# A change to a kernel

A Trainium2 kernel in raw Bass. Each change is traced through the code before it is run; then its result is given, and at the end why.

## The inputs

From the reference program:

~~~python
D_MODEL = 1024
BATCH = 1
SEQ = 256
DEPTH = 2
GRID_W = 64
HEAD_DIM = 64
A_Q_HEADS = 8
A_KV_HEADS = 2
A_GROUP = A_Q_HEADS // A_KV_HEADS
B_HEADS = 4
B_V_DIM = 2 * HEAD_DIM
A_WIDTH = A_Q_HEADS * HEAD_DIM
B_WIDTH = B_HEADS * B_V_DIM
A_Q_COLS = A_Q_HEADS * HEAD_DIM
A_KV_COLS = A_KV_HEADS * HEAD_DIM
B_QK_COLS = 2 * B_HEADS * HEAD_DIM
B_V_COLS = B_HEADS * B_V_DIM
IN_COLS = A_Q_COLS + 2 * A_KV_COLS + 2 * B_QK_COLS + B_V_COLS
N_BRANCH = 2
D_FF = 2816
Q_BLOCK = 128
ROPE_THETA = 10000.0
ROPE_AXIS_DIM = HEAD_DIM // 2
N_ADA = 9
EPS = 1e-6
CTX_LEN = 256
MIX_HALF = D_MODEL // 2
RET_HEADS = 4
RET_DV = MIX_HALF // RET_HEADS
RET_DK = RET_DV // 2
RET_DECAY_BASE = 5
GLA_HEADS = 4
GLA_DV = MIX_HALF // GLA_HEADS
GLA_DK = GLA_DV // 2
GLA_GATE_RANK = 16
GLA_GATE_TAU = 16.0
SCAN_CHUNK = 64
RET_QK = RET_HEADS * RET_DK
RET_V = RET_HEADS * RET_DV
GLA_QK = GLA_HEADS * GLA_DK
GLA_V = GLA_HEADS * GLA_DV
ATT_HEAD_DIM = 64
ATT_Q_HEADS = D_MODEL // ATT_HEAD_DIM
def setup_inputs(seed=0):
    out = dict(first_inputs(seed))
    for name, value in second_inputs(seed + 1).items():
        if name != "x":
            out[name + "_2"] = value
    return out
def setup_inputs(seed=0):
    import zlib
    import numpy as np
    out = dict(_drawn_inputs(seed))
    spreads = {}
    factors = {'ada_b': 4.479,
     'norm_g': 7.278,
     'qk_g': 8.0,
     'lam_p': 8.0,
     'subln_g': 8.0,
     'b_gate': 24.742,
     'final_g': 2.777,
     'ev_gla_gk_b_2': 8.0,
     'ev_gla_norm_g_2': 91.068,
     'od_sink_2': 34.157,
     'ev_ret_theta_2': 6.468}
    for name, (base, spread) in spreads.items():
        noise = np.random.default_rng([zlib.crc32(name.encode()), seed]).standard_normal(out[name].shape)
        drawn = base * np.exp(spread * noise) if base else spread * noise
        out[name] = __import__('jax').numpy.asarray(drawn.astype(out[name].dtype))
    for name, factor in factors.items():
        out[name] = (out[name] * factor).astype(out[name].dtype)
    return out
~~~

## The kernel

This version passes the check below. Parts that the changes do not touch are left out, as marked.

~~~python
from contextlib import ExitStack
import numpy as np
import concourse.bass as bass
from concourse import mybir
F32 = mybir.dt.float32
F32R = mybir.dt.float32r
ALU = mybir.AluOpType
ACT = mybir.ActivationFunctionType
AX_X = mybir.AxisListType.X
P = 128
T = 256
D = 1024
KB = D // P
# ... lines 14 to 24 left out
def shape_constants():
    i = np.arange(P)
    t = np.arange(T)
    ident = np.eye(P)
# ... lines 29 to 71 left out
        self.sem, self.name, self.book, self.count = sem, name, book, 0
# ... lines 73 to 80 left out
    def at(self, key):
        if self.book["known"]:
            return self.book[self.name, key]
        return 1
def program(nc, A, out_ap, book):
    ctx = ExitStack()
    with ctx:
        def sb(name, shape, dt=F32):
            return ctx.enter_context(nc.sbuf_tensor(name, shape, dt))
        def sem(name):
            return ctx.enter_context(nc.semaphore(name))
# ... lines 92 to 100 left out
        hid = sb("hid", [P, 3, 2, T])
        resx = sb("resx", [P, KB, T])
        resc = sb("resc", [P, KB, T])
        nraw = sb("nraw", [P, KB, T])
# ... lines 105 to 107 left out
        pcol = sb("pcol", [P, 512])
        cact = sb("cact", [P, 3, KB])
# ... lines 110 to 112 left out
        R = ctx.enter_context(nc.psum_tensor("R", [P, 4, 512], F32))
# ... lines 114 to 117 left out
        ident, ones = K("ident"), K("ones")
# ... lines 119 to 122 left out
        def part(at, blocks, width=T):
            return arena[:, at * 256:at * 256 + blocks * width].rearrange("p (b t) -> p b t", b=blocks)
        rows, row_at, nrow = [], {}, 0
        def add_rows(name, ap, r):
            nonlocal nrow
            row_at[name] = nrow
            done = 0
            while done < r:
                g, o = (nrow + done) // P, (nrow + done) % P
                k = min(r - done, P - o)
                rows.append((g, o, k, 0, P, ap[done:done + k, :]))
                done += k
            nrow += r
# ... lines 136 to 144 stand in the diff
                r = nrow
                for half in range(2):
                    rows.append((r // P, r % P, 1, 64 * half, 64, A["qk_g"][l, i:i + 1, :]))
                row_at["qk_g", l, i] = r
                nrow += 1
        add_rows("subln_g", A["subln_g"], 2)
        add_rows("b_gate", flat(A["b_gate"], "l d"), 32)
        add_rows("final_g", A["final_g"].rearrange("(r c) -> r c", c=P), 8)
        add_rows("gla_g", A["ev_gla_norm_g_2"], 1)
        add_rows("ada_b", flat(A["ada_b"], "l d"), 144)
        add_rows("b_mod", flat(A["b_mod_2"], "l d"), 96)
        add_rows("ln_g", flat(A["ln_g_2"], "l i d"), 32)
        add_rows("ln_b", flat(A["ln_b_2"], "l i d"), 32)
        groups = (nrow + P - 1) // P
        assert groups * P <= 512
        def pc(name, k=0, n=1):
            a = row_at[name] + k
            return pcol[:, a:a + n]
# ... lines 163 to 173 left out
        stat = ecol[:, 80:160]
        def ada(l, v):
            return (A["ada_w"], l, v, 0, row_at["ada_b"] + 72 * l + 8 * v, ("ada", l, v))
        def wmod(l, v, which):
            return (A["w_mod_2"], l, v, which, row_at["b_mod"] + 48 * l + 8 * v, ("mod", l, v, which))
        MODS = {
# ... lines 180 to 186 left out
            "evx": ([wmod(1, 0, 2), wmod(1, 1, 2)], []),
# ... lines 188 to 190 left out
        for phase in MODS:
            mod_first[phase] = m
            for v in MODS[phase][0] + MODS[phase][1]:
                mod_col[v[5]] = m
                m += 1
        NMOD = m
        def mc(key, k=0, n=1):
            a = mod_col[key] * KB + k
# ... lines 199 to 205 stand in the diff
                  ("odc", 2), ("odx", 6), ("odo", 4), ("M1", 32)]
        first, n = {}, 0
        for name, k in PHASES:
# ... lines 209 to 215 left out
        ff0 = {name: i for i, name in enumerate(("F0", "F1", "F2", "F3", "Mc", "M0", "M1"))}
# ... lines 217 to 219 left out
        mod_step = sem("mod_step")
        mod_turned = sem("mod_turned")
        mod_taken = sem("mod_taken")
# ... lines 223 to 228 stand in the diff
        out_landed = sem("out_landed")
        pe_out = signal("pe_out")
        act_out = signal("act_out")
        dve_out = signal("dve_out")
# ... lines 233 to 237 left out
        hidp = hid[:].rearrange("p s f t -> p (s f) t")
        words = lambda ap: ap.rearrange("p b t -> p (b t)")
        rstd = hid[:, 2, 1, :]
        EVEN = {
# ... lines 242 to 252 left out
            "sp": [words(part(4 + 2 * i, 2)).rearrange("p (c e) -> p c e", c=4) for i in range(2)],
# ... lines 254 to 258 left out
            "vtok": part(24, 4), "p": [part(28 + 4 * i, 2, 512) for i in range(2)],
            "pt": [part(36 + 4 * i, 4) for i in range(2)],
        }
        one_block = lambda at: part(at, 1)[:, 0, :]
        beside_even = (part(24, 8), one_block(45), one_block(46), Y[:, 2, 0:T], Y[:, 3, 0:T])
        beside_mlp = (part(0, 8), one_block(8), one_block(9), R[:, 1, 0:T], R[:, 1, T:2 * T])
        STATS = {"n6": beside_even, "lc0": beside_even, "lx0": beside_mlp, "lc1": beside_mlp,
                 "lx2": (nraw[:], one_block(8), one_block(9), R[:, 1, 0:T], R[:, 0, 0:T]),
                 "lx1": (part(24, 8), one_block(32), one_block(33), Y[:, 2, 0:T], Y[:, 3, 0:T])}
        alone = (nraw[:], rstd, hid[:, 2, 0, :], R[:, 1, 0:T], R[:, 0, 0:T])
        stats_of = lambda key: STATS.get(key, alone)
        EVEN_ORDER = (0, 1, 2, 3, 4, 5, 6, 7, 10, 11, 8, 9)
        MLP_LN = {"Mc": ("lx0", resx), "M0": ("lc1", resc)}
        EVEN_LN = {"c": ("n6", resx), "x": ("lc0", resc)}
        block = ctx.enter_context(nc.Block())
        @block.sync
        def _(sp):
            sp.wait_ge(dve_out.sem, dve_out.at("rows_clear0"))
            for g, o, k, c0, w, src in rows:
                sp.dma_start(arena[o:o + k, g * P + c0:g * P + c0 + w], src).then_inc(param_landed, 16)
            small = arena[0:1, 1024:1024 + 16 + 8 + 512]
            sp.dma_start(small[:, 0:16], A["od_sink_2"]).then_inc(param_landed, 16)
            sp.dma_start(small[:, 16:24], A["ev_ret_theta_2"].rearrange("a b c -> a (b c)")).then_inc(param_landed, 16)
            sp.dma_start(small[:, 24:536], A["lam_p"].rearrange("a b c -> (a b c)").rearrange("(a c) -> a c", a=1)).then_inc(param_landed, 16)
            def load(n, src, i=0, shape=(8, 256)):
                if n >= RING or not isinstance(i, int):
                    sp.wait_ge(lo_done, START + n - RING + 1 + 6 * i)
                dst = stage[:, n % RING, :].rearrange("p (a b) -> p a b", a=shape[0])
                sp.dma_start(dst, src).then_inc(chunk_landed[n % RING], 16)
# ... lines 288 to 292 left out
            def table_load(which, after):
                sp.wait_ge(*after)
                a = BASE_W + which * TABLE_W
                sp.dma_start(table[:], A["const"][:, a:a + TABLE_W]).then_inc(table_landed.sem, table_landed.dma(which))
            def ffn(name, l, i):
                n = first[name]
                g, u, d = A["ffn_wg"][l, i], A["ffn_wu"][l, i], A["ffn_wd"][l, i]
                load(n, cols(g, 0))
                load(n + 1, cols(u, 0))
                with sp.Fori(0, BODIES) as b:
# ... lines 303 to 307 left out
            def mlp(name, l):
                n = first[name]
                w1, w2 = A["mlp_w1_2"][l], A["mlp_w2_2"][l]
                load(n, cols(w1, 0))
                with sp.Fori(0, BODIES) as b:
# ... lines 313 to 319 left out
            def mixer(l):
                linear(f"in{l}", A["w_in"][l], 9)
                linear(f"gate{l}", A["w_gate"][l], 8)
                n = first[f"out{l}"]
                for c in range(2):
                    load(n + c, cols(A["w_ba"][l], c, 512), 0, (4, 512))
                for c in range(2):
                    load(n + 2 + c, cols(A["w_bb"][l], c, 512), 0, (4, 512))
                for c in range(4):
                    load(n + 4 + c, cols(A["w_o"][l], c))
            def even_small(which):
                sp.wait_ge(dve_out.sem, dve_out.at(("even_free", which)))
                e = EVEN
                key = lrw_landed
                sp.dma_start(e["lrw"], A["ev_w_in_2"][0].rearrange("(k p) n -> p k n", p=P)[:, :, 3072:3104]).then_inc(key.sem, key.dma((which, 0)))
                sp.dma_start(e["gkw"], A["ev_gla_gk_w_2"][0].rearrange("a r n -> r a n")).then_inc(key.sem, key.dma((which, 1)))
                sp.dma_start(e["gkb"], A["ev_gla_gk_b_2"].rearrange("a b n -> a (b n)")).then_inc(key.sem, key.dma((which, 2)))
            table_load(0, (param_landed, 0))
            ffn("F0", 0, 0)
            mixer(0)
            ffn("F1", 0, 1)
            ffn("F2", 1, 0)
            mixer(1)
            ffn("F3", 1, 1)
            table_load(1, (dve_out.sem, dve_out.at("table_free")))
            ev = A["ev_w_in_2"][0]
# ... lines 346 to 349 left out
            linear("evoc", A["ev_w_out_2"][0], 4)
            even_small("x")
            for c in range(12):
                load(first["evx"] + c, cols(ev, EVEN_ORDER[c]))
            linear("evox", A["ev_w_out_2"][0], 4)
            mlp("Mc", 0)
            mlp("M0", 0)
            linear("odc", A["od_w_qkv_2"][0], 2, 4)
            linear("odx", A["od_w_qkv_2"][0], 6)
            linear("odo", A["od_w_out_2"][0], 4)
            mlp("M1", 1)
            for a in range(2):
                sp.wait_ge(act_out.sem, act_out.at(("out", a)))
                sp.dma_start(out_ap[0, a * P:(a + 1) * P, :], words(part(4 * a, 4))).then_inc(out_landed, 16)
            sp.wait_ge(out_landed, 32)
        @block.gpsimd
        def _(pool):
            def mod_load(m, w, l, v, i=0):
                for q in range(4):
                    c = 4 * m + q
                    if c >= 2:
                        pool.wait_ge(mod_step, 2 * (c - 1) + 8 * i)
                    src = w[l].rearrange("(k p) n -> p k n", p=P)[:, 2 * q:2 * q + 2, bass.ds(v * 1024, 1024)]
                    pool.dma_start(modw[:, c % 2, :].rearrange("p (a b) -> p a b", a=2), src).then_inc(mod_landed[c % 2], 16)
            for phase, (single, loop) in MODS.items():
                m = mod_first[phase]
# ... lines 376 to 382 left out
        def _(pe):
# ... lines 384 to 419 left out
            def down_chunk(n, slot, i, opens, ends=None):
                pe.wait_ge(lo_done, START + n + 1 + 6 * i)
                for d in range(8):
# ... lines 423 to 428 left out
                    if ends in MODS and d == 5:
                        turn_mod(ends, mod_first[ends] + len(MODS[ends][0]) + len(MODS[ends][1]) - 1)
                last.then_inc(chunk_used, 1)
            def ffn(name):
# ... lines 433 to 449 left out
                with pe.Fori(0, BODIES) as b:
                    for j in range(2):
                        up_gate(1 + j, n + 2 + 3 * j, b)
                        up(1 + j, n + 3 + 3 * j, b)
                        if j == 0:
                            turn_mod(name, m, b)
# ... lines 456 to 461 left out
            def mlp(name):
# ... lines 463 to 479 left out
                with pe.Fori(0, BODIES) as b:
                    for j in range(3):
                        up(1 + j, n + 1 + 2 * j, b)
                        if j == 0 and m is not None:
                            turn_mod(name, m, b)
                        down(j, n + 2 + 2 * j, b)
                down(15, n + 31)
            def turn_mod(phase, m, i=0, banks=None):
                banks = R[:, 2:4, :] if banks is None else banks
                pe.wait_ge(mod_step, 8 * (m + 1) + 8 * i)
# ... lines 490 to 496 stand in the diff
                if key == "n6":
                    pe.wait_ge(dve_out.sem, dve_out.at((key, "res", 3)))
                if key in ("lx0", "lc1"):
                    pe.wait_ge(dve_out.sem, dve_out.at((key, "centered", 3)))
                for h in range(4):
                    pe.wait_ge(act_out.sem, act_out.at((key, "sq", h)))
                    for k in range(2 * h, 2 * h + 2):
                        last = mm(out, ones, src[:, k, :], start=k == 0, stop=k == 7, skip_group_check=True)
                last.then_inc(pe_out.sem, pe_out.next((key, "sum")))
            def mean_sums(key, src):
                if key in ("lc0", "lx1"):
                    pe.wait_ge(dve_out.sem, dve_out.at((key, "res", 3)))
                for k in range(8):
                    if k % 2 == 0:
                        pe.wait_ge(dve_out.sem, dve_out.at((key, "res", k // 2)))
                    last = mm(stats_of(key)[3], ones, src[:, k, :], start=k == 0, stop=k == 7, skip_group_check=True)
                last.then_inc(pe_out.sem, pe_out.next((key, "mean")))
            def rms_stat(key):
                column_sums(key)
                if key != "n0":
                    keep_warm(R[:, 1, :], 22)
            def ln_stat(key, res):
                mean_sums(key, res)
                column_sums(key)
                if key != "lx3":
                    keep_warm(R[:, 2, :], 36)
            def transpose(out, src, n=P):
# ... lines 524 to 530 stand in the diff
            pe.wait_ge(x_landed, 32)
            for s, (src, res) in enumerate(((arena[:, 2048:4096], resx), (nraw[:].rearrange("p b t -> p (b t)"), resc))):
                v = src.rearrange("p (a d) -> p a d", a=2)
                for k in range(KB):
                    for a in range(2):
                        last = transpose(Y[:, k // 2, (k % 2) * T + a * P:(k % 2) * T + (a + 1) * P],
                                         v[:, a, k * P:(k + 1) * P])
# ... lines 538 to 548 stand in the diff
                n = first[f"in{l}"]
                proj = part(0, 18)
                first_chunk(n, R[:, 0, :], ("in", l))
                qk_banks = ((0, 2, Y[:, 0, :]), (2, 2, Y[:, 1, :]), (4, 1, R[:, 3, 0:T]))
                for c in range(9):
# ... lines 554 to 557 left out
                    if c == 3:
                        for g, (a, w, bank) in enumerate(qk_banks):
                            pe.wait_ge(act_out.sem, act_out.at(("hsq", l, g)))
                            mm(bank, K("blk"), words(part(18, 5)[:, a:a + w, :]), start=True, stop=True) \
                                .then_inc(pe_out.sem, pe_out.next(("hsum", l, g)))
                    if c == 4:
                        turn_mod(f"in{l}", mod_first[f"in{l}"], banks=Y[:, 2:4, :])
                    if c == 5:
                        for g, (a, w, bank) in enumerate(qk_banks):
# ... lines 567 to 569 left out
                    if c == 7:
                        pe.wait_ge(dve_out.sem, dve_out.at(("roped", l, 2)))
                        for e, sel in enumerate(("sel_even", "sel_odd")):
# ... lines 573 to 575 left out
                pe.wait_ge(act_out.sem, act_out.at(("kdup", l)))
# ... lines 577 to 586 left out
                turned = nraw[:].rearrange("p b t -> p (b t)")
                pt_a = turned[:, 0:1024].rearrange("p (h k q) -> p h k q", h=2, k=2)
                pt_d = turned[:, 1024:1536].rearrange("p (k q) -> p k q", k=2)
                prob = lambda s: (part(41, 2), hid[:, 0, :, :]) if s % 2 == 0 else (hid[:, 1, :, :], hid[:, 2, :, :])
                def scores(s):
                    hp, qt = s // 2, s % 2
                    if s >= 2:
                        pe.wait_ge(act_out.sem, act_out.at(("exp", l, s - 2)))
# ... lines 595 to 633 left out
                for s in range(8):
                    scores(s)
                    if s == 0:
                        pe.wait_ge(act_out.sem, act_out.at(("vtok", l)))
# ... lines 638 to 651 left out
                for c in range(4):
# ... lines 653 to 667 left out
                    if c == 0:
                        pe.wait_ge(act_out.sem, act_out.at(("osq", l)))
# ... lines 670 to 676 left out
            def even(which):
                e = EVEN
                proj, vtok = e["proj"], e["vtok"]
                E = EVEN
# ... lines 681 to 687 left out
                for c in range(12):
# ... lines 689 to 705 left out
                    if c == 2:
                        pe.wait_ge(act_out.sem, act_out.at(("lr", which)))
# ... lines 708 to 714 left out
                if which == "x":
                    pe.wait_ge(mod_taken, mod_first["evx"] + 2)
                pe.wait_ge(drained.sem, drained.at(("ev", which, 11)))
                pe.wait_ge(act_out.sem, act_out.at(("la", which)))
# ... lines 719 to 728 left out
                def decays(u):
                    kind, blk, d = u // 4, (u // 2) % 2, u % 2
                    if kind == 1:
                        pe.wait_ge(dve_out.sem, dve_out.at(("la", which)))
                        if u >= 5:
                            pe.wait_ge(act_out.sem, act_out.at(("ee", which, u - 1)))
# ... lines 735 to 757 left out
                def states(u):
                    kind, blk, b = u // 4, (u // 2) % 2, u % 2
                    pe.wait_ge(drained.sem, drained.at(("ke", which, u)))
                    if u == 0:
                        pe.wait_ge(act_out.sem, act_out.at(("vt", which)))
# ... lines 763 to 796 left out
                def norm_sums(p):
                    pe.wait_ge(act_out.sem, act_out.at(("osq", which, p)))
# ... lines 799 to 816 left out
                pe.wait_ge(act_out.sem, act_out.at(("orstd", which, 2)))
# ... lines 818 to 820 left out
            def odd():
                O = ODD
# ... lines 823 to 835 left out
                for kt in range(4):
                    for f in range(2):
                        src = O["v"][:, f, kt * P:(kt + 1) * P]
                        last = transpose(Y[:, kt // 2, (kt % 2) * T + f * P:(kt % 2) * T + (f + 1) * P], src)
                last.then_inc(pe_out.sem, pe_out.next("odvt"))
                for g in range(5):
# ... lines 842 to 844 left out
                    src = [O["q"][:, 2 * g:2 * g + 2, :]] if g < 4 else [O["k"][:, 0, 0:T], O["k"][:, 1, 0:T]]
# ... lines 846 to 852 left out
                pe.wait_ge(act_out.sem, act_out.at("odvt"))
# ... lines 854 to 856 left out
                pe.wait_ge(act_out.sem, act_out.at("odkdup"))
                def scores(h):
                    r = 64 * (h % 2)
                    if h >= 2:
                        pe.wait_ge(act_out.sem, act_out.at(("odexp", h - 2)))
# ... lines 862 to 917 left out
            for k in range(KB):
                if k % 2 == 0:
                    pe.wait_ge(act_out.sem, act_out.at(("final", "n", k // 2)))
# ... lines 921 to 924 left out
        def _(act):
# ... lines 926 to 931 left out
            def done(ins, key):
                ins.then_inc(act_out.sem, act_out.next(key))
# ... lines 934 to 941 left out
            def gate_act(name, func, j, bank, slot, used, i=0, per=2):
# ... lines 943 to 947 left out
                f(hid[:, slot, :, :].rearrange("p f t -> p (f t)"), bank, func).then_inc(act_done, 1)
            def hidden_hi(name, j, slot, i=0, per=2):
# ... lines 950 to 954 left out
                nc.scalar.copy(hhi[:, slot, :, :], hid[:, slot, :, :]).then_inc(hidhi_done, 1)
            def ffn(name):
# ... lines 957 to 959 left out
                gate_act(name, ACT.Silu, 0, R[:, 0, :], 0, n)
                hidden_hi(name, 0, 0)
                with act.Fori(0, BODIES) as b:
                    for j in range(2):
# ... lines 964 to 966 left out
                        gate_act(name, ACT.Silu, 1 + j, R[:, 0, :], s, n + 2 + 3 * j, b)
# ... lines 968 to 990 left out
                        body(b)
                conv(n + 33)
            def squares(key, src, ready):
                nc.scalar.preload_act_table_set(LN_EXP)
                for h in range(4):
                    if key == "n0":
                        act.wait_ge(act_out.sem, act_out.at(("turned", 1)))
                    else:
                        act.wait_ge(dve_out.sem, dve_out.at(ready(h)))
                    done(f(stats_of(key)[0][:, 2 * h:2 * h + 2, :], src[:, 2 * h:2 * h + 2, :], ACT.Square), (key, "sq", h))
            def inv_root(out, src, n, eps):
                link(f(out, src, ACT.Ln, scale=1.0 / n, bias=eps))
                return f(out, out, ACT.Exp, scale=-0.5)
            def split_hi(key, blocks=KB, at=0, src=None, q=0):
                src = nraw if src is None else src
                for h in range(blocks // 2):
                    act.wait_ge(dve_out.sem, dve_out.at((key, "n", q + h)))
                    done(nc.scalar.copy(xhi[:, at + 2 * h:at + 2 * h + 2, :], src[:, 2 * h:2 * h + 2, :]), (key, "xhi", q + h))
            def root(key, eps):
                act.wait_ge(pe_out.sem, pe_out.at((key, "sum")))
                _, dst, _, _, sums = stats_of(key)
                done(inv_root(dst, sums, D, eps), (key, "rstd"))
            def shifted_hi(target, shift):
                for k in range(KB):
                    if k % 2 == 0:
                        act.wait_ge(dve_out.sem, dve_out.at((target, "n", k // 2)))
                    last = f(xhi[:, k, :], nraw[:, k, :], ACT.Identity, bias=shift(k))
                    if k % 2 == 1:
                        done(last, (target, "xhi", k // 2))
            def rms(key, target, l, i):
                if key != "n0":
                    squares(key, resx, lambda h: (key, "res", h))
                root(key, eps6)
                shifted_hi(target, lambda k: mc(("ada", l, 3 * i), k))
# ... lines 1025 to 1037 stand in the diff
            squares("n0", resx, None)
            conv(0)
            conv(1)
            act.wait_ge(dve_out.sem, dve_out.at("lamdot"))
            done(f(stat[0:1, 0:4], stat[0:1, 0:4], ACT.Exp), "lamexp")
            act.wait_ge(dve_out.sem, dve_out.at("small"))
            link(f(ec("theta"), ec("theta"), ACT.Exp))
            done(f(ec("lg_all"), ec("theta"), ACT.Ln, scale=-1.0, bias=one), "lg")
            def mixer(l):
                n = first[f"in{l}"]
                proj = part(0, 18)
                for c in range(9):
# ... lines 1050 to 1053 left out
                    if c == 2:
                        nc.scalar.preload_act_table_set(LN_EXP)
                        act.wait_ge(drained.sem, drained.at(("in", l, 2)))
                        for g, (a, w) in enumerate(((0, 2), (2, 2), (4, 1))):
                            done(f(part(18, 5)[:, a:a + w, :], proj[:, a:a + w, :], ACT.Square), ("hsq", l, g))
                    if c == 3:
                        for g, (a, w, sums) in enumerate(((0, 2, Y[:, 0, :]), (2, 2, Y[:, 1, :]), (4, 1, R[:, 3, 0:T]))):
# ... lines 1061 to 1070 left out
                prob = lambda s: (part(41, 2), hid[:, 0, :, :]) if s % 2 == 0 else (hid[:, 1, :, :], hid[:, 2, :, :])
                turned = nraw[:].rearrange("p b t -> p (b t)")
                pt_a = turned[:, 0:1024].rearrange("p (h k q) -> p (h k) q", h=2, k=2)
                pt_d = turned[:, 1024:1536].rearrange("p (k q) -> p k q", k=2)
                def exps(s):
# ... lines 1076 to 1078 left out
                    for h in range(2):
                        f(pa[:, h, :], R[:, 2 + s % 2, h * T:(h + 1) * T], ACT.Exp, scale=SCALE,
                          bias=stat[:, o + 4 + h:o + 5 + h], accum_out=stat[:, o + 8 + h:o + 9 + h])
                    for h in range(2):
                        last = f(pd[:, h, :], pd[:, h, :], ACT.Exp, scale=SCALE,
                                 bias=stat[:, o + 6 + h:o + 7 + h], accum_out=stat[:, o + 10 + h:o + 11 + h])
# ... lines 1085 to 1135 left out
            def even(which):
                E = EVEN
# ... lines 1138 to 1140 left out
                def exps(u):
# ... lines 1142 to 1144 left out
                    if kind == 0:
                        src = K("pos_f" if d == 0 else "pos_b")
                        plus, minus = ec("lg", 2 * d + blk, 1), ec("neglg", 2 * d + blk, 1)
                    else:
                        act.wait_ge(pe_out.sem, pe_out.at(("bcum", which, u)))
                        src, plus, minus = R[:, 0, 0:T], 1.0 / 16.0, -1.0 / 16.0
# ... lines 1151 to 1212 left out
            def odd():
                O = ODD
# ... lines 1215 to 1269 left out
            rms("n0", "F0", 0, 0)
# ... lines 1271 to 1292 left out
            ln("lx2", resx)
            shifted_hi("M1", lambda k: ec("shift", k, 1))
            mlp("M1")
            ln("lx3", resx)
            for k in range(KB):
                if k % 2 == 0:
                    act.wait_ge(dve_out.sem, dve_out.at(("final", "n", k // 2)))
                last = f(nraw[:, k, :], resx[:, k, :], ACT.Identity, bias=pc("ln_b", 24 + k))
# ... lines 1301 to 1306 left out
        def _(dve):
# ... lines 1308 to 1313 left out
            def done(ins, key):
                ins.then_inc(dve_out.sem, dve_out.next(key))
# ... lines 1316 to 1322 left out
                v.tensor_tensor(wlo[:, s, :], stage[:, s, :], whi[:, s, :].bitcast(F32), ALU.subtract).then_inc(lo_done, 1)
            def mod_step_op(phase, m, which, t, i=0):
                c = 4 * m + t // 2
                if t % 2 == 0:
# ... lines 1327 to 1335 stand in the diff
                    dve.wait_ge(mod_step, 8 * m + t + 8 * i)
                    v.scalar_tensor_tensor(out=acc, in0=w, scalar=cc, in1=acc, op0=ALU.mult, op1=ALU.add).then_inc(mod_step, 1)
            def mod_single(phase, q, lo, hi):
                for t in range(lo, hi):
                    mod_step_op(phase, mod_first[phase] + q, MODS[phase][0][q][3], t)
# ... lines 1341 to 1344 left out
            def take_mod(m, i=0, banks=None):
                banks = R[:, 2:4, :] if banks is None else banks
                dve.wait_ge(mod_turned, m + 1 + i)
                dst = mcol[:, 8 * m:8 * m + 8] if isinstance(i, int) else mcol[:, bass.ds(8 * i + 8 * m, 8)]
                v.tensor_reduce(dst, banks.rearrange("p a (k n) -> p (a k) n", k=4), AX_X, ALU.add).then_inc(mod_taken, 1)
            def mod_bias(phase, a=0, end=None):
                vectors = MODS[phase][0] + MODS[phase][1]
                end = len(vectors) if end is None else end
                dve.wait_ge(mod_taken, mod_first[phase] + end)
                while a < end:
# ... lines 1355 to 1357 left out
                    m, row = mod_first[phase] + a, vectors[a][4]
                    cols = mcol[:, 8 * m:8 * (m + b - a)]
                    last = v.tensor_tensor(cols, cols, pcol[:, row:row + 8 * (b - a)], ALU.add)
                    a = b
                link(last)
            def gated(name, j, bank, slot, i=0, per=2, used=0):
# ... lines 1364 to 1366 left out
                h = hid[:, slot, :, :].rearrange("p f t -> p (f t)")
                v.tensor_tensor(h, h, h if bank is None else bank, ALU.mult).then_inc(gated_done, 1)
            def hidden_lo(name, j, slot, i=0, per=2):
                dve.wait_ge(hidhi_done, pair0[name] + j + 1 + per * i)
                v.tensor_tensor(hlo[:, slot, :, :], hid[:, slot, :, :], hhi[:, slot, :, :].bitcast(F32), ALU.subtract) \
                    .then_inc(hidden_ready, 1)
            def ffn(name):
# ... lines 1374 to 1376 left out
                mod_single(name, 0, 0, 4)
# ... lines 1378 to 1380 left out
                mod_single(name, 0, 4, 8)
                with dve.Fori(0, BODIES) as b:
                    for j in range(2):
# ... lines 1384 to 1389 left out
                        if j == 0:
                            take_mod(m, b)
# ... lines 1392 to 1467 left out
            def split_lo(key, src=None, at=0, blocks=KB, q=0):
                src = nraw if src is None else src
                for h in range(blocks // 2):
                    dve.wait_ge(act_out.sem, act_out.at((key, "xhi", q + h)))
# ... lines 1472 to 1479 left out
            def take_root(key, eps):
                dve.wait_ge(act_out.sem, act_out.at((key, "rstd")))
# ... lines 1482 to 1484 left out
            def final_norm(key):
                take_root(key, 1e-6)
                for k in range(KB):
                    last = v.scalar_tensor_tensor(out=resx[:, k, :], in0=resx[:, k, :], scalar=pc("final_g", k), in1=stats_of(key)[1],
                                                  op0=ALU.mult, op1=ALU.mult)
                link(last)
            def rms(key, target, l, i):
# ... lines 1492 to 1494 left out
                normal_split(key, target, resx, lambda k: mc(("ada", l, 3 * i), k))
            def normal_split(key, target, res, shift):
                rs = stats_of(key)[1]
                def normal(q):
                    for k in (2 * q, 2 * q + 1):
                        last = v.scalar_tensor_tensor(out=nraw[:, k, :], in0=res[:, k, :], scalar=ec("scale", k, 1), in1=rs,
                                                      op0=ALU.mult, op1=ALU.mult)
                    done(last, (target, "n", q))
                def lo(q):
                    dve.wait_ge(act_out.sem, act_out.at((target, "xhi", q)))
                    for k in (2 * q, 2 * q + 1):
                        last = v.scalar_tensor_tensor(out=xlo[:, k, :], in0=nraw[:, k, :], scalar=shift(k),
# ... lines 1507 to 1549 left out
                if split:
                    split_lo(key)
                else:
                    own((key, "n", 3))
# ... lines 1554 to 1566 stand in the diff
            link(v.tensor_tensor(prod, lam[:, :, 0, :], lam[:, :, 1, :], ALU.mult))
            done(v.tensor_reduce(stat[0:1, 0:4], prod, AX_X, ALU.add), "lamdot")
            dve.wait_ge(pe_out.sem, pe_out.at("small"))
            v.tensor_copy(ec("sink"), R[:, 1, 0:16])
            done(v.tensor_copy(ec("theta"), R[:, 1, 16:24]), "small")
            dve.wait_ge(act_out.sem, act_out.at("lamexp"))
            e = stat[0:1, 0:4].rearrange("p (l a) -> p l a", a=2)
            link(v.tensor_tensor(stat[0:1, 4:6], e[:, :, 1], e[:, :, 0], ALU.subtract))
            for l in range(2):
                lam_init = 0.8 - 0.6 * float(np.exp(-0.3 * l))
                last = v.tensor_scalar(stat[0:1, 4 + l:5 + l], stat[0:1, 4 + l:5 + l], -lam_init, None, ALU.add)
# ... lines 1578 to 1581 left out
            dve.wait_ge(act_out.sem, act_out.at("lg"))
            lg = ec("lg_all").rearrange("p (a h) -> p a h", h=2)
            v.tensor_copy(ec("lg")[0:64, :], lg[0:64, :, 0])
            link(v.tensor_copy(ec("lg")[64:128, :], lg[64:128, :, 1]))
# ... lines 1586 to 1591 stand in the diff
            def ada_residual(name, key, l, i):
                link(v.tensor_scalar(ec("g2x"), mc(("ada", l, 3 * i + 2), 0, 8), 0.5, None, ALU.mult))
                ff_residual(name, key, resx, lambda k: ec("g2x", k, 1), 33)
            def mixer(l):
# ... lines 1596 to 1607 left out
                for c in range(9):
                    conv(n + c + 2)
                    if c == 4:
                        take_mod(m, banks=Y[:, 2:4, :])
                        for g, (a, w, _) in enumerate(qk_banks):
                            dve.wait_ge(act_out.sem, act_out.at(("hrstd", l, g)))
                            gain = pcol[:, row_at["qk_g", l, a // 4]:row_at["qk_g", l, a // 4] + 1]
# ... lines 1615 to 1621 left out
                    for _ in range(steps[c]):
                        mod_single(f"in{l}", t // 8, t % 8, t % 8 + 1)
                        t += 1
                prob = lambda s: (part(41, 2), hid[:, 0, :, :]) if s % 2 == 0 else (hid[:, 1, :, :], hid[:, 2, :, :])
                dist = qk_table
                def maxima(s):
# ... lines 1628 to 1632 left out
                    v.tensor_reduce(stat[:, o:o + 2], R[:, 2 + s % 2, :].rearrange("p (h k) -> p h k", h=2), AX_X, ALU.max)
# ... lines 1634 to 1638 left out
                    link(v.tensor_reduce(stat[:, o + 2:o + 4], pd, AX_X, ALU.max))
                    done(v.tensor_scalar(stat[:, o + 4:o + 8], stat[:, o:o + 4], -SCALE, None, ALU.mult), ("max", l, s))
                def normalise(s):
                    pa, pd = prob(s)
                    o = 20 * (s % 2)
                    dve.wait_ge(act_out.sem, act_out.at(("exp", l, s)))
                    link(v.reciprocal(stat[:, o + 12:o + 16], stat[:, o + 8:o + 12]))
                    link(v.tensor_scalar(stat[:, o + 15:o + 16], stat[:, o + 15:o + 16], ec("neglam", l, 1), None, ALU.mult))
                    v.tensor_scalar(pd[:, 0, :], pd[:, 0, :], stat[:, o + 14:o + 15], None, ALU.mult).then_inc(dve_chain, 1)
                    links[0] += 1
                    for h in range(2):
                        v.tensor_scalar(pa[:, h, :], pa[:, h, :], stat[:, o + 12 + h:o + 13 + h], None, ALU.mult)
                    dve.wait_ge(dve_chain, links[0])
                    done(v.scalar_tensor_tensor(out=pd[:, 0, :], in0=pd[:, 1, :], scalar=stat[:, o + 15:o + 16], in1=pd[:, 0, :],
# ... lines 1653 to 1665 left out
                for c in range(4):
                    conv(n + c + 2)
                    if c == 1:
                        dve.wait_ge(act_out.sem, act_out.at(("orstd", l)))
# ... lines 1670 to 1702 left out
            def even(which, res):
                E = EVEN
# ... lines 1705 to 1708 left out
                for c in range(12):
# ... lines 1710 to 1724 left out
                    if c == 4:
                        dve.wait_ge(act_out.sem, act_out.at(("la", which)))
# ... lines 1727 to 1732 left out
                def decays(u):
                    kind, blk, d, b = u // 4, (u // 2) % 2, u % 2, u % 2
                    q, k = proj[:, 12 * kind + blk, :], proj[:, 12 * kind + 2 + blk, :]
                    dve.wait_ge(act_out.sem, act_out.at(("ee", which, u)))
# ... lines 1737 to 1752 left out
                def scan(u):
                    d, b = u % 2, u % 2
                    sp = E["sp"][b]
# ... lines 1756 to 1771 left out
                def y_out(p):
                    kind, blk = p // 2, p % 2
                    dve.wait_ge(act_out.sem, act_out.at(("orstd", which, p)))
# ... lines 1775 to 1806 left out
            def odd():
                O = ODD
# ... lines 1809 to 1838 left out
                def normalise(h):
                    o = 20 * (h % 2)
                    dve.wait_ge(act_out.sem, act_out.at(("odexp", h)))
# ... lines 1842 to 1920 left out
~~~

## The check

Each version is built for the chip and then run in the instruction-level simulator with its race detector on. The run must end, and the outputs must be finite and agree with the reference within bounds. A version can fail by a data race, a semaphore race, a deadlock, NaN or inf, wrong values, a read of memory that it has not written, or a refusal by the build. The simulator fills memory that was never written with NaN and refuses most reads of bytes that still belong to an earlier tile.

## Change 1, to the kernel above

~~~diff
--- before.py
+++ after.py
@@ -136,9 +136,6 @@
         def flat(ap, pattern):
             return ap.rearrange(pattern + " -> (" + pattern.replace("(", "").replace(")", "") + ")") \
                      .rearrange("(r c) -> r c", c=P)
-        add_rows("c", flat(A["c"], "b d"), 8)
-        add_rows("c_2", flat(A["c_2"], "b d"), 8)
-        add_rows("c_ctx_2", A["c_ctx_2"].rearrange("(r c) -> r c", c=P), 8)
         add_rows("norm_g", flat(A["norm_g"], "l i d"), 48)
         for l in range(2):
             for i in range(2):
@@ -199,7 +196,7 @@
             return mcol[:, a:a + n]
         macc_arena = arena[:, 43 * 256:47 * 256]
         macc_even = hid[:].rearrange("p s f t -> p (s f t)")[:, 0:1024]
-        macc_of = lambda phase: macc_even if phase == "evx" else macc_arena
+        macc_of = lambda phase, m: macc_even if phase == "evx" or m == 1 else macc_arena
         PHASES = [("F0", 33), ("in0", 9), ("gate0", 8), ("out0", 8), ("F1", 33),
                   ("F2", 33), ("in1", 9), ("gate1", 8), ("out1", 8), ("F3", 33),
                   ("evc", 12), ("evoc", 4), ("evx", 12), ("evox", 4), ("Mc", 32), ("M0", 32),
@@ -223,6 +220,7 @@
         act_done, gated_done = sem("act_done"), sem("gated_done")
         hidhi_done, hidden_ready = sem("hidhi_done"), sem("hidden_ready")
         param_landed = sem("param_landed")
+        c_landed = sem("c_landed")
         table_landed = signal("table_landed")
         x_landed = sem("x_landed")
         lrw_landed = signal("lrw_landed")
@@ -490,7 +488,7 @@
                 if m > 0:
                     pe.wait_ge(mod_taken, m + i)
                 for k in range(KB):
-                    last = nc.tensor.transpose(banks[:, k // 4, (k % 4) * P:(k % 4 + 1) * P], macc_of(phase)[:, k * P:(k + 1) * P], ident)
+                    last = nc.tensor.transpose(banks[:, k // 4, (k % 4) * P:(k % 4 + 1) * P], macc_of(phase, m)[:, k * P:(k + 1) * P], ident)
                 last.then_inc(mod_turned, 1)
             def column_sums(key):
                 src, _, _, _, out = stats_of(key)
@@ -524,7 +522,7 @@
                 return nc.tensor.transpose(out, src, ident[0:n, 0:n])
             nparam = 16 * (len(rows) + 4)
             pe.wait_ge(param_landed, nparam)
-            pe.wait_ge(dve_out.sem, dve_out.at("rows_clear"))
+            pe.wait_ge(dve_out.sem, dve_out.at("rows_clear0"))
             for g in range(groups):
                 last = transpose(R[:, 0, g * P:(g + 1) * P], arena[:, g * P:(g + 1) * P])
             last.then_inc(pe_out.sem, pe_out.next("params"))
@@ -538,11 +536,11 @@
                 last.then_inc(pe_out.sem, pe_out.next(("turned", s)))
                 pe.wait_ge(act_out.sem, act_out.at(("turned", s)))
             rms_stat("n0")
-            turn_mod("start", 0)
             small = arena[0:1, 1024:1024 + 536]
             mm(R[:, 1, 0:24], ones[0:1, :], small[:, 0:24], start=True, stop=True).then_inc(pe_out.sem, pe_out.next("small"))
             pe.wait_ge(dve_out.sem, dve_out.at("lam"))
             mm(R[:, 1, 0:2], ones[0:1, :], stat[0:1, 4:6], start=True, stop=True).then_inc(pe_out.sem, pe_out.next("lam"))
+            turn_mod("start", 0)
             turn_mod("start", 1)
             keep_warm(R[:, 1, :], 24)
             def mixer(l):
@@ -1025,13 +1023,16 @@
             def ln(key, res):
                 squares(key, res, lambda h: (key, "centered", h))
                 root(key, eps5)
+            for a, src in enumerate((A["c"].rearrange("b (k p) -> p (b k)", p=P), A["c_2"].rearrange("b (k p) -> p (b k)", p=P),
+                                     A["c_ctx_2"].rearrange("(k p) -> p k", p=P))):
+                act.dma_start(cact[:, a, :], src).then_inc(c_landed, 16)
             act.dma_start(base[:], A["const"][:, 0:BASE_W]).then_inc(param_landed, 16)
             act.dma_start(arena[:, 2048:4096].rearrange("p (a d) -> p a d", a=2),
                           A["x"].rearrange("b (a p) d -> p (b a) d", p=P)).then_inc(x_landed, 16)
             act.dma_start(nraw[:].rearrange("p b t -> p (b t)").rearrange("p (a d) -> p a d", a=2),
                           A["ctx_2"].rearrange("b (a p) d -> p (b a) d", p=P)).then_inc(x_landed, 16)
-            act.wait_ge(dve_out.sem, dve_out.at("pcol"))
-            done(f(cact[:].rearrange("p a k -> p (a k)"), pcol[:, 0:24], ACT.Silu), "cact")
+            act.wait_ge(c_landed, 48)
+            done(f(cact[:], cact[:], ACT.Silu), "cact")
             for s, res in enumerate((resx, resc)):
                 act.wait_ge(pe_out.sem, pe_out.at(("turned", s)))
                 done(nc.scalar.copy(res[:].rearrange("p b t -> p (b t)").rearrange("p (b t) -> p b t", b=4), Y[:]), ("turned", s))
@@ -1327,9 +1328,9 @@
                     dve.wait_ge(mod_landed[c % 2], 16 * (c // 2 + 1) + 32 * i)
                 w = modw[:, c % 2, (t % 2) * 1024:(t % 2) * 1024 + 1024]
                 cc = cact[:, which, t:t + 1]
-                acc = macc_of(phase)
+                acc = macc_of(phase, m)
                 if t == 0:
-                    if m > 0:
+                    if m > 1:
                         dve.wait_ge(mod_turned, m + i)
                     v.tensor_scalar(acc, w, cc, None, ALU.mult).then_inc(mod_step, 1)
                 else:
@@ -1554,13 +1555,10 @@
             for i, count in enumerate((lo_done, gated_done, hidden_ready, act_done)):
                 v.memset(stat[:, 72 + i:73 + i], 0.0).then_inc(count, START)
             done(v.memset(arena[:, (groups - 1) * P:groups * P], 0.0), "rows_clear0")
-            dve.wait_ge(param_landed, 16 * (len(rows) + 4))
-            done(v.memset(stat[:, 79:80], 0.0), "rows_clear")
+            dve.wait_ge(act_out.sem, act_out.at("cact"))
+            mod_single("start", 0, 0, 8)
             dve.wait_ge(pe_out.sem, pe_out.at("params"))
             done(v.tensor_copy(pcol[:], R[:, 0, :]), "pcol")
-            dve.wait_ge(act_out.sem, act_out.at("cact"))
-            mod_single("start", 0, 0, 8)
-            take_mod(0)
             small = arena[0:1, 1024:1024 + 536]
             lam = small[:, 24:536].rearrange("p (x a n) -> p x a n", x=4, a=2)
             prod = arena[0:1, 1600:1600 + 256].rearrange("p (x n) -> p x n", x=4)
@@ -1586,6 +1584,7 @@
             v.tensor_scalar(pc("b_gate", 0, 32), pc("b_gate", 0, 32), 0.5, None, ALU.mult)
             done(v.tensor_scalar(ec("neglg"), ec("lg"), -1.0, None, ALU.mult), "neglg")
             mod_single("start", 1, 0, 8)
+            take_mod(0)
             conv(0)
             take_mod(1)
             mod_bias("start")
~~~

### Trace

1. The diff, hunk by hunk.
- Rows: `c`, `c_2`, `c_ctx_2` leave `rows`/`row_at`; every later `row_at` drops by 24.
- `macc_of(phase, m)`: m == 1 now uses `macc_even`, which is `hid` flat 0:1024.
- New semaphore `c_landed`.
- `turn_mod` passes m to `macc_of`.
- The PE waits on `"rows_clear0"` in place of `"rows_clear"`.
- The PE runs `turn_mod("start", 0)` (R banks 2, 3) after the `small` and `lam` matmuls.
- ACT issues three DMAs into `cact`, waits `c_landed` 48 and applies Silu in place; the wait on `"pcol"` is gone.
- DVE: the t == 0 wait on `mod_turned` now applies only for m > 1.
- DVE: the `param_landed` wait and the `stat[:, 79:80]` memset go; `mod_single("start", 0, 0, 8)` runs before the `pcol` copy.
- DVE: `take_mod(0)` moves after `mod_single("start", 1, 0, 8)`.

2. Row counts. New total: 48 + 4 + 2 + 32 + 8 + 1 + 144 + 96 + 32 + 32 = 399. The old total was 423. Both give `groups` = 4, so `arena[:, 384:512]` is cleared and rows 399 to 511 of the last group read as zero. SP waits on `rows_clear0` before the row DMAs, so the memset cannot overwrite them. `nparam = 16 * (len(rows) + 4)` follows `rows`; the 4 are three `small` loads and `base`. The count agrees.

3. Does anything still need `"rows_clear"`? The PE waits for all of `param_landed` and for `rows_clear0` before the transposes. DVE reads `small` for `prod` only after `dve.wait_ge(pe_out.sem, pe_out.at("params"))`, and the PE raises that after its own param wait. The parameter data is therefore ordered for DVE transitively. Whether anyone reads `stat` column 79 before writing it lies in left-out lines; the printed ones do not.

4. `cact` by DMA. `cact` is [P, 3, 8] F32. Each source is 1024 elements seen as p by k, matching `cact[:, a, :]`. The last dim has a stride of 128 elements, so about 1024 descriptors of 4 bytes per DMA. That is slow, but far below 65,535 per engine. ACT waits for 48 = 3 × 16, the full total on a semaphore with no other user, so every byte has landed. Silu in place is a same-index read and write. DVE waits on `"cact"` before reading. This closes. The old layout, pcol column r = row r, is the same k-by-p order.

5. `hid` as accumulator for m = 1. Flat `hid` has 3·2·256 = 1536 columns. The n0 `rstd` is `hid[:, 2, 1, :]`, columns 1280:1536, disjoint from 0:1024. F0's first write to slot 0 is ACT's `gate_act(name, ACT.Silu, 0, R[:, 0, :], 0, n)`, which consumes a PE product. The PE issues F0 after `turn_mod("start", 1)`, and TensorE matmuls complete in order, so the transpose has read `hid` by then. The m = 1, t = 0 step overwrites its buffer with `tensor_scalar`, so no unwritten byte is read. Slot 0's accumulator in `macc_arena` (columns 11008:12032) stays untouched until m = 2, which waits `mod_turned` >= 2.

6. Counts and cycles. DVE: m = 0 brings `mod_step` to 8, m = 1 to 16, then `take_mod(0)` waits `mod_turned` >= 1. The PE needs `mod_step` >= 8 for turn 0, then `mod_step` >= 16 and `mod_taken` >= 1 for turn 1, then DVE takes 1. Pool's chunk 4 waits `mod_step` >= 6, chunk 7 waits 12. Turn 0 stands after the PE's wait on `"lam"`, which DVE reaches without needing turn 0: it needs ACT's `cact`, the first four modw loads, `params`, `small` and ACT's `lamexp`. No cycle appears. `keep_warm(R[:, 1, :], 24)` follows turn 1, whose wait on step 16 comes after DVE's reads of bank 1.

7. The removed `act.wait_ge(dve_out.sem, dve_out.at("pcol"))`: what else did it order? The PE writes the parameter transposes into `R[:, 0, g * P:(g + 1) * P]`, all 512 columns of bank 0, and DVE reads them with `v.tensor_copy(pcol[:], R[:, 0, :])`. The next PE writer of bank 0 must wait for that read. It is `rms_stat("n0")`: `stats_of("n0")` falls to `alone`, because `STATS` has no n0 entry, and `alone` ends in `R[:, 0, 0:T]`. So `column_sums` does `mm(out, ones, ...)` into `R[:, 0, 0:256]`.

8. In the old code the chain was pcol → ACT's cact → ACT's `("turned", s)` copies → `squares("n0")` → the PE's `pe.wait_ge(act_out.sem, act_out.at((key, "sq", h)))`. In the new code the waits from `params` to that matmul are:
- PE: `x_landed` 32; `("turned", 0)` and `("turned", 1)` from ACT; `(n0, "sq", h)` from ACT.
- ACT: `c_landed` 48; PE's `("turned", s)`; and in `squares`, for n0, only its own `("turned", 1)`. The `dve_out` wait there is in the else branch.
- `column_sums` itself waits on DVE only for n6, lx0 and lc1.

No DVE event stands in that path. The diff hunks meet the printed lines without a gap here: the `params` increment is followed by `pe.wait_ge(x_landed, 32)`, and the ACT hunk by `squares("n0", resx, None)`.

9. Could timing or another edge cover it? DVE now runs eight `mod_step` operations of 1024 columns, fed by four 1 MiB modw loads, before it even waits for `params`. The PE needs x, ctx, ACT's three `cact` loads and Silu, two ACT round trips and ACT's squares. So the sums can well land before the copy, and `pcol` columns 0:256 would then hold column sums. In any case nothing orders the DVE read and the PE write of the same bank 0 and the same quadrants. The Trainium skill's PSUM page calls simultaneous access of a bank and quadrant by two engines a collision, and requires a semaphore between them.

10. ACT's `root("n0")` also reads `R[:, 0, 0:T]` after `(n0, "sum")`, but ACT first waits for DVE's `"lamdot"` and `"small"`, which DVE raises after the pcol copy, so this read is ordered. It is not the same fault seen from a second engine.

11. Weighing. The rows, the `cact` load, the split accumulator and the semaphore counts hold. The dropped pcol wait removes the only edge protecting PSUM bank 0 between DVE's `tensor_copy` of the parameters and the n0 column sums. Wrong `pcol` values would be a later consequence; with the race detector on, the unordered pair should be reported first. The forecast is a data race on R bank 0.

Verdict before the run: it fails with a data race (chance of passing: 4 in 100).

### Result

The version was refused by the build.

~~~text
ValueError: Your last dimension for in_c_dram ap.ap=[[1, 128], [128, 8]] isn't contiguous! This results in O(n) DMAs for 1 element each. Fix or silence with `dma_start(..., allow_slow_non_contiguous=True)` or `with nc.allow_non_contiguous_dma(reason=...)`, which add [1, 1] padding
  line 1917, in kernel: program(nc, args, out, book)
  line 922, in program: @block.scalar
  line 1028, in _: act.dma_start(cact[:, a, :], src).then_inc(c_landed, 16)
~~~

## Trying a fix

The build refuses line 1028, ACT's `cact` DMA. The message names `in_c_dram` with pattern `[[1, 128], [128, 8]]`: 128 partitions step by 1, but the last dimension takes 8 elements 128 apart. The new `"b (k p) -> p (b k)"` view causes this, and the same slip stands in the `c_2` and `c_ctx_2` views. A repair can make each partition's eight values adjacent. Element `8 * p + k` does so, provided that the weights in `mod_load` use the same row split; the product is summed over all p and k, so the pairing is all that matters. This keeps the direct load without silencing the check. Steps 7 and 8 also found that the `"pcol"` wait had vanished before `rms_stat("n0")`; the PE needs it before it rewrites `R` bank 0.

~~~diff
--- before.py
+++ after.py
@@ -368,5 +368,5 @@
                     if c >= 2:
                         pool.wait_ge(mod_step, 2 * (c - 1) + 8 * i)
-                    src = w[l].rearrange("(k p) n -> p k n", p=P)[:, 2 * q:2 * q + 2, bass.ds(v * 1024, 1024)]
+                    src = w[l].rearrange("(p k) n -> p k n", p=P)[:, 2 * q:2 * q + 2, bass.ds(v * 1024, 1024)]
                     pool.dma_start(modw[:, c % 2, :].rearrange("p (a b) -> p a b", a=2), src).then_inc(mod_landed[c % 2], 16)
             for phase, (single, loop) in MODS.items():
@@ -536,4 +536,5 @@
                 last.then_inc(pe_out.sem, pe_out.next(("turned", s)))
                 pe.wait_ge(act_out.sem, act_out.at(("turned", s)))
+            pe.wait_ge(dve_out.sem, dve_out.at("pcol"))
             rms_stat("n0")
             small = arena[0:1, 1024:1024 + 536]
@@ -1024,6 +1025,6 @@
                 squares(key, res, lambda h: (key, "centered", h))
                 root(key, eps5)
-            for a, src in enumerate((A["c"].rearrange("b (k p) -> p (b k)", p=P), A["c_2"].rearrange("b (k p) -> p (b k)", p=P),
-                                     A["c_ctx_2"].rearrange("(k p) -> p k", p=P))):
+            for a, src in enumerate((A["c"].rearrange("b (p k) -> (b p) k", p=P), A["c_2"].rearrange("b (p k) -> (b p) k", p=P),
+                                     A["c_ctx_2"].rearrange("(p k) -> p k", p=P))):
                 act.dma_start(cact[:, a, :], src).then_inc(c_landed, 16)
             act.dma_start(base[:], A["const"][:, 0:BASE_W]).then_inc(param_landed, 16)
~~~

Each partition now reads eight adjacent floats, and column t of `cact` meets weight row `8 * p + t`. The PE wait orders DVE's `pcol` copy before the n0 sums and, through them, ACT's root. It adds no cycle: DVE reaches `pcol` with only `cact`, the weight chunks and `params`, all raised earlier. What remains is a left-out reader of `cact`, or a left-out use that rested on `rows_clear` or on ACT's old wait. A pass is likely. Chance of passing: 82 in 100.

The patched version passed the check.

The run confirms that the build accepts the contiguous views and that outputs stay within bounds with the re-split weights; it was not run on a chip. The patch cures the refusal. The `"pcol"` wait restores a missing order, but no run tested it alone. It gives up an overlap: the n0 sums now wait for DVE's first eight `mod_step` operations, which the change put ahead of the `pcol` copy.

## Why change 1 failed

The rule that decides the case is the builder's own check, stated in the message: in raw Bass, as here, a DMA source whose last dimension is not contiguous is refused unless that is explicitly allowed. The Trainium skill's DMA page gives the cost behind it: a strided last dimension lowers to one descriptor per element. Before the change, the three vectors came in as rows through `"(r c) -> r c"`, whose last dimension is contiguous, and the PE's parameter transposes turned them.

On a chip. The build refuses this version, so no program exists and nothing reaches a chip.

The trace in hindsight. Step 4 went wrong. It wrote that the last dim "has a stride of 128 elements", counted about 1024 descriptors of 4 bytes, judged "That is slow, but far below 65,535 per engine", and then wrote "This closes." It tested the layout against the descriptor limit and the semaphore count, and assumed without checking that the builder accepts a slow pattern. The printed rearrange with p first and k last, on a call with no allowance argument, was the evidence. Step 11 repeated the error: it counted the `cact` load among the parts that hold, and it forecast that the run would report a data race on `R` bank 0 first.

The race that steps 7 to 10 derive is a different matter. The printed waits do leave the read of `R[:, 0, :]` into `pcol` unordered with the n0 sums in bank 0, but the build stopped first. The patched version carries the missing wait, so no run showed that race. The row total of 399 and the `mod_step` counts hold on recounting.

To carry over. When a change adds a DMA or alters its rearrange, write out the source's [step, count] pairs. If, in raw Bass, the last dimension takes several elements with a step greater than 1, and neither the call nor a block around it allows that, expect this builder to refuse it, before any question of ordering arises.
